# A change to a kernel

A Trainium2 kernel in raw Bass. Each change is traced through the code before it is run; then its result is given, and at the end why.

## The inputs

From the reference program:

~~~python
D_MODEL = 1024
BATCH = 1
SEQ = 512
DEPTH = 2
BLOCK_Q = 128
EPS = 1e-6
SB_HEADS = 8
SB_HEAD_DIM = 64
MLA_HEADS = 8
MLA_Q_LORA = 256
MLA_KV_LORA = 128
MLA_NOPE = 64
MLA_ROPE = 32
MLA_V = 64
ROPE_THETA = 10000.0
DSA_HEADS = 8
DSA_HEAD_DIM = 64
IDX_HEADS = 8
IDX_DIM = 32
TOPK_MAX = 256
REL_BUCKETS = 32
REL_MAX_DIST = 128
N_BRANCH = 3
BRANCH_WIDTH = 512
IN_SIZES = (SB_HEADS * SB_HEAD_DIM, SB_HEADS * SB_HEAD_DIM, SB_HEADS * SB_HEAD_DIM,
            MLA_Q_LORA, MLA_KV_LORA, MLA_ROPE,
            DSA_HEADS * DSA_HEAD_DIM, DSA_HEAD_DIM, DSA_HEAD_DIM,
            IDX_HEADS * IDX_DIM, IDX_DIM, IDX_HEADS,
            BRANCH_WIDTH, BRANCH_WIDTH, BRANCH_WIDTH,
            N_BRANCH * D_MODEL)
D_IN = sum(IN_SIZES)
kernel_name = 'hybrid_sb_mla_dsa_gated_block'
_gather_rows = jax.vmap(lambda a, i: a[i])
_drawn_inputs = setup_inputs
def setup_inputs(seed: int = 0) -> dict:
    key = jax.random.key(seed)
    ks = jax.random.split(key, 17)
    f32 = jnp.float32
    def nrm(k, shape, scale):
        return jax.random.normal(k, shape, f32) * scale
    def gain(k, shape):
        return 1.0 + 0.02 * jax.random.normal(k, shape, f32)
    x = jax.random.normal(ks[0], (BATCH, SEQ, D_MODEL), f32)
    offset = jax.random.randint(ks[1], (BATCH, 1), 0, 1024, dtype=jnp.int32)
    positions = offset + jnp.arange(SEQ, dtype=jnp.int32)[None, :]
    return {
        'x': x,
        'positions': positions,
        'norm_g': gain(ks[2], (DEPTH, D_MODEL)),
        'w_in': nrm(ks[3], (DEPTH, D_MODEL, D_IN), D_MODEL ** -0.5),
        'mla_q_norm_g': gain(ks[4], (DEPTH, MLA_Q_LORA)),
        'mla_kv_norm_g': gain(ks[5], (DEPTH, MLA_KV_LORA)),
        'mla_w_uq': nrm(ks[6], (DEPTH, MLA_Q_LORA, MLA_HEADS * (MLA_NOPE + MLA_ROPE)), MLA_Q_LORA ** -0.5),
        'mla_w_ukv': nrm(ks[7], (DEPTH, MLA_KV_LORA, MLA_HEADS * (MLA_NOPE + MLA_V)), MLA_KV_LORA ** -0.5),
        'mla_q_g': gain(ks[8], (DEPTH, MLA_NOPE + MLA_ROPE)),
        'mla_k_g': gain(ks[9], (DEPTH, MLA_NOPE + MLA_ROPE)),
        'dsa_q_g': gain(ks[10], (DEPTH, DSA_HEAD_DIM)),
        'dsa_k_g': gain(ks[11], (DEPTH, DSA_HEAD_DIM)),
        'rel_bias': nrm(ks[12], (REL_BUCKETS, DSA_HEADS), 0.5),
        'gate_b': nrm(ks[13], (DEPTH, N_BRANCH, D_MODEL), 0.02),
        'w_branch': nrm(ks[14], (DEPTH, N_BRANCH, BRANCH_WIDTH, D_MODEL), BRANCH_WIDTH ** -0.5),
        'w_out': nrm(ks[15], (DEPTH, D_MODEL, D_MODEL), D_MODEL ** -0.5),
    }
def setup_inputs(seed=0):
    import zlib
    import numpy as np
    out = dict(_drawn_inputs(seed))
    spreads = {}
    factors = {'norm_g': 3.956,
     'mla_q_norm_g': 8.0,
     'mla_kv_norm_g': 8.0,
     'mla_q_g': 8.0,
     'mla_k_g': 8.0,
     'dsa_q_g': 8.0,
     'dsa_k_g': 8.0,
     'gate_b': 8.0}
    for name, (base, spread) in spreads.items():
        noise = np.random.default_rng([zlib.crc32(name.encode()), seed]).standard_normal(out[name].shape)
        drawn = base * np.exp(spread * noise) if base else spread * noise
        out[name] = __import__('jax').numpy.asarray(drawn.astype(out[name].dtype))
    for name, factor in factors.items():
        out[name] = (out[name] * factor).astype(out[name].dtype)
    return out
~~~

## The kernel

This version passes the check below. Parts that the changes do not touch are left out, as marked.

~~~python
from contextlib import ExitStack
import math
import numpy as np
import concourse.bass as bass
from concourse import mybir
ALU = mybir.AluOpType
ACT = mybir.ActivationFunctionType
F32 = mybir.dt.float32
F32R = mybir.dt.float32r
BF16 = mybir.dt.bfloat16
I32 = mybir.dt.int32
AX_X = mybir.AxisListType.X
P = 128
D = 1024
S = 512
DEPTH = 2
KT = D // P
ST = S // P
HEADS = 8
HD = 64
NOPE, ROPE = 64, 32
QK = NOPE + ROPE
Q_LORA, KV_LORA = 256, 128
IDX_DIM = 32
# ... lines 25 to 36 left out
SLAB = 2 * P
# ... lines 38 to 52 left out
def constants():
# ... lines 54 to 57 left out
    ones = np.ones((P, P))
    per_head = (r[:, None] // HD == r[None, :] // HD) * 1.0
# ... lines 60 to 86 left out
SLABS = slab_plan()
NS = len(SLABS)
SLAB_NO = {n: i for i, n in enumerate(SLABS)}
RAW, RING = 2, 2
INDEX_UNITS = [(h, t) for h in range(HEADS) for t in range(1, ST)]
N_STICK = HEADS * ST
N_SOFT = 2 * HEADS * ST
S_RING, T_RING = 2, 2
# ... lines 95 to 97 left out
N_MLA = N_SOFT // 2
# ... lines 99 to 110 left out
SPLIT_AT = {4: "sa_k1", 5: "ds_q0", 9: "c_q", 11: "ds_q1", 14: "uq", 16: "ukv"}
CQ_SPLIT = 14
SEQ = (2, 3, 0, 1)
BIAS_OUT = 4
# ... lines 115 to 121 stand in the diff
        self.n, self.events = 0, {}
    def tick(self, *event, by=1):
        self.n += by
        self.events[self.layer.l, event] = self.n
        return self.sem, by
# ... lines 127 to 130 left out
    def at(self, *event):
        return self.of(self.layer.l, *event)
# ... lines 133 to 136 left out
def build(nc, x, positions, norm_g, w_in, q_norm_g, kv_norm_g, w_uq, w_ukv, mla_q_g, mla_k_g,
# ... lines 138 to 141 left out
    with ctx:
# ... lines 143 to 147 left out
        ctx.enter_context(nc.sbuf_tensor("arena", [P, arena_bytes // 4], F32))
        base = arena_base
        cursor = [base]
        def place(name, shape, dt, at=None):
            size = int(np.prod(shape[1:])) * (2 if dt == BF16 else 4)
            size = (size + 31) // 32 * 32
            if at is None:
                at = cursor[0]
                cursor[0] += size
                assert cursor[0] <= base + arena_bytes, (name, cursor[0] - base)
            return nc.alloc_sbuf_tensor_at(name, shape, dt, offset=at), at + size
        def sb(name, shape, dt=F32):
            return place(name, shape, dt)[0]
        mats = sb("mats", [P, N_MATS * P + 4])
        eye, suffix_f, all_later_f, ones, per_head, first_qk = (
# ... lines 163 to 166 left out
        big_eye = sb("big_eye", [P, P], BF16)
        causal = sb("causal", [P, P], BF16)
# ... lines 169 to 175 stand in the diff
        stat = sb("stat", [P, 64])
        x_sb = sb("x_sb", [P, ST, D])
        h_hi = sb("h_hi", [P, KT, S], F32R)
        h_lo = sb("h_lo", [P, KT, S], F32R)
        raw = sb("raw", [P, RAW, KT * SLAB])
        w_hi = sb("w_hi", [P, RING, KT * SLAB], F32R)
        w_lo = sb("w_lo", [P, RING, KT * SLAB], F32R)
# ... lines 183 to 192 left out
        sa_q_at = cursor[0]
        sa_q = sb("sa_q", [P, 4, S])
        sa_k = sb("sa_k", [P, 4, S])
        sa_v_at = cursor[0]
        sa_v = sb("sa_v", [P, ST, BW])
# ... lines 198 to 204 stand in the diff
        cq_hi = sb("cq_hi", [P, 2, S], F32R)
        cq_lo = sb("cq_lo", [P, 2, S], F32R)
        ckv_hi = sb("ckv_hi", [P, S], F32R)
        ckv_lo = sb("ckv_lo", [P, S], F32R)
# ... lines 209 to 214 left out
        q_sq, k_rs = norm_sq, norm_rs
        LAST_NORM = FILL[-1]
        tmp_at = cursor[0]
        soft3, at = place("soft", [P, 3, S], F32, tmp_at)
        sp_hi, at = place("sp_hi", [P, 2, STRIPS], F32R, at)
        gain_row = place("gain_row", [P, D], F32, at)[0]
        stick_a, end = place("stick_a", [P, 2, S], F32, at)
        probs, at = place("probs", [P, PR, S], F32, tmp_at)
        probs_even, at = place("probs_even", [P, STRIPS], F32, at)
        probs_odd, at = place("probs_odd", [P, ODD, S], F32, at)
        probs_dsa = place("probs_dsa", [P, 4, S], F32, tmp_at + PR * S * 4)[0]
        ix_q_hi, at = place("ix_q_hi", [P, 2, S], F32R, tmp_at)
        ix_q_lo, at = place("ix_q_lo", [P, 2, S], F32R, at)
        ix_k, at = place("ix_k_parts", [P, S], F32R, at)
        ix_relu, at = place("ix_relu", [P, 3, S], F32, at)
        ix_k_low, at = place("ix_k_low", [2 * IDX_DIM, S], F32R, at)
# ... lines 231 to 241 left out
        br_hi, at = place("br_hi", [P, 4, S], F32R, u_at)
        br_lo, at = place("br_lo", [P, 4, S], F32R, at)
        merged, at = place("merged", [P, KT, S], F32, at)
        assert at <= sa_v_at, (at, sa_v_at)
        gate, at = place("gate", [P, 4, S], F32, sa_v_at + 4 * S * 4)
        z_sig, at = place("z_sig", [P, 2, S], F32, at)
        m_lo, at = place("m_lo", [P, KT, S], F32R, at)
# ... lines 249 to 253 left out
        pos_f, at = place("pos_f", [P, S], F32, norm_at)
        edge, at = place("edge", [P, P], F32, at)
        step_f, at = place("step_w", [P, 32], F32, at)
        prev_f, at = place("prev_w", [P, 32], F32, at)
# ... lines 258 to 265 left out
        bank = [ctx.enter_context(nc.psum_tensor(f"bank{i}", [P, S], F32)) for i in range(8)]
# ... lines 267 to 272 left out
        setup_dve = signal("setup_dve")
# ... lines 274 to 279 left out
        gains_in = signal("gains_in")
# ... lines 281 to 290 left out
        dense = signal("dense")
        act_evac = signal("act_evac")
        dve_evac = signal("dve_evac")
        pool_work = signal("pool_work")
        norm_sum = signal("norm_sum")
# ... lines 296 to 314 left out
        logits = signal("logits")
        row_max = signal("row_max")
        probs_exp = signal("probs_exp")
        row_inv = signal("row_inv")
        probs_normed = signal("probs_normed")
# ... lines 320 to 331 left out
        gain_row_in = signal("gain_row_in")
# ... lines 333 to 339 stand in the diff
                dense_tiles += [f"g{n}_{4 * half + m}" for m in range(4)]
        TILE = {t: i for i, t in enumerate(dense_tiles)}
# ... lines 342 to 354 stand in the diff
                return branch, tile + "z"
            return dve_evac, tile
        def hslab(name, kt, a, b, hi=True, width=2 * P):
            t = w_hi if hi else w_lo
# ... lines 359 to 399 left out
        def column(e, signal, i, rows, src):
            e.dma_start(gains[rows, :, i:i + 1], src.rearrange("l (p o) -> p l o", o=1)).then_inc(*signal.tick(i, rows.start, by=16))
# ... lines 402 to 407 left out
        def _(sp_eng):
            e = sp_eng
            layer.l = 0
            def pieces(name, l):
                slot = raw[:, SLAB_NO[name] % RAW, :]
# ... lines 413 to 424 left out
                if name == "uq":
                    v = slot[:, 0:2 * 8 * P].rearrange("p (c h n) -> p c h n", c=2, h=HEADS)
                    src = w_uq[l].rearrange("(c p) (h n) -> p c h n", p=P, h=HEADS)
                    return [r for c in range(2) for r in (
                        (v[:, c, :, 0:QK], src[:, c, :, :]),
# ... lines 430 to 436 stand in the diff
                if name.startswith("up"):
# ... lines 438 to 486 left out
            def load_gains():
                with nc.allow_non_contiguous_dma(reason="one gain per partition, once"):
                    column(e, gains_in, 0, slice(0, P), kv_norm_g)
                    column(e, gains_in, 1, slice(0, P), q_norm_g[:, 0:P])
                    column(e, gains_in, 2, slice(0, P), q_norm_g[:, P:2 * P])
                    for i, g in ((5, dsa_q_g), (6, dsa_k_g)):
                        column(e, gains_in, i, slice(0, HD), g)
# ... lines 494 to 499 stand in the diff
                                        gate_b[ll, n].rearrange("(m p) -> p m", p=P)
                                        ).then_inc(*gains_in.tick("b", ll, n, by=16))
# ... lines 502 to 509 left out
            for layer.l in range(DEPTH):
                for name in SLABS[0 if layer.l else 6:SLAB_NO["ukv"] + 1]:
# ... lines 512 to 518 stand in the diff
                for j in range(DSA_STEPS):
# ... lines 520 to 536 left out
        def last_use(name):
# ... lines 538 to 541 left out
            if name == "ckv_dsk":
                return dense, ("ds_k",)
            if name in ("ix_q", "c_q"):
                return dense, (f"{name}1",)
# ... lines 546 to 552 stand in the diff
                return out_mm, (int(name[3]), int(name[5]), 1)
            if name[0] in "zg":
                return dense, (f"{name[0]}{name[1]}_{2 * int(name[3]) + 1}",)
            return dense, (f"{name[:-1]}{2 * int(name[-1]) + 1}",)
# ... lines 557 to 566 left out
        def split_hi(e, name, part=None):
# ... lines 568 to 572 left out
            e.copy(w_hi[:, s % RING, a:b], raw[:, s % RAW, a:b]).then_inc(*hi_ready.tick(name, part or 0))
        def split_lo(e, name, part=None):
# ... lines 575 to 577 left out
            e.tensor_tensor(w_lo[:, s % RING, a:b], raw[:, s % RAW, a:b],
                            w_hi[:, s % RING, a:b].bitcast(F32), ALU.subtract).then_inc(*lo_signal(name).tick(name))
        soft_units = ([("mla", h, t) for h in range(HEADS) for t in range(ST)]
                      + [("dsa", 2 * pair + o, t) for pair in range(HEADS // 2) for t in range(ST) for o in range(2)])
        def s_bank(u):
            return bank[2 + u % S_RING] if u < N_MLA else bank[(u - N_MLA) % 4]
        def t_bank(u):
            return bank[2 + S_RING + u % T_RING]
        def turned(u):
            br, h, t = soft_units[u]
            w = P * (t + 1)
            if br == "dsa":
# ... lines 590 to 593 left out
        def turned_before(u):
            br, h, t = soft_units[u]
# ... lines 596 to 609 left out
        def _(pe):
# ... lines 611 to 639 left out
            for layer.l in range(DEPTH):
# ... lines 641 to 644 left out
                    pe.wait_ge(*lo_signal(name).at(name))
# ... lines 646 to 652 stand in the diff
                    back = 2 if i < FIRST_GATE + 2 else 4
                    if i >= 2 and i not in (FIRST_GATE + 2, FIRST_GATE + 3):
                        sig, key = reader(dense_tiles[i - back])
                        pe.wait_ge(*sig.at(key))
                    return dbank(tile)
                def three(out_ap, terms, start=True, stop=True):
                    n = len(terms)
                    for i, (lh, ll, rh, rl) in enumerate(terms):
                        pe.matmul(out_ap, lh, rh, start=start and i == 0, stop=False)
                        pe.matmul(out_ap, lh, rl, start=False, stop=False)
                        mm = pe.matmul(out_ap, ll, rh, start=False, stop=stop and i == n - 1)
                    return mm
# ... lines 665 to 788 left out
                def norm(tile, weights, src, start=True, stop=True, k=P):
                    b = bank[3 if tile == LAST_NORM else NORM]
                    mm = pe.matmul(b[:, :], weights[0:k, :], src[0:k, :], start=start, stop=stop)
                    mm.then_inc(*norm_sum.tick(tile))
# ... lines 793 to 818 left out
                def pv_of(p):
                    for u, o, pair, kt, w in stick_units(p):
                        if o == 0:
                            pe.wait_ge(*prob_masked.at(u + 1))
                            if kt == ST - 1 and pair:
                                pe.wait_ge(*y_out["stick"].at(pair - 1))
                        h = 2 * pair + o
                        pe.matmul(bank[Y][HD * o:HD * o + HD, kt * P:S], sa_v[:, kt, h * HD:(h + 1) * HD],
                                  stick_a[:, o, 0:w], start=kt == ST - 1, stop=kt == 0,
                                  skip_group_check=True).then_inc(*pv_done.tick("stick", u))
                def fill(i, slot):
                    if (i, slot) in HALF_AT:
# ... lines 831 to 834 left out
                        mm = project(tile, name, a, P, part=part)
# ... lines 836 to 842 stand in the diff
                    if s >= T_RING:
# ... lines 844 to 850 stand in the diff
                        use("uq")
                        pe.wait_ge(*dve_evac.at("c_q1lo"))
# ... lines 853 to 871 stand in the diff
                        pe.wait_ge(*dve_evac.at("ds_v"))
                    elif tile == LAST_NORM:
                        pe.wait_ge(*stick_prob.at(N_STICK - 3))
                    elif k and tile != "c_q1":
                        pe.wait_ge(*act_evac.at(NORMED[k - 1] + "ln"))
                    pe.wait_ge(*act_evac.at(tile + "sq"))
# ... lines 878 to 881 left out
                    elif tile == "ds_k":
                        norm(tile, ones, norm_sq, k=HD)
                    else:
                        norm(tile, ones if tile == "c_kv" else per_head, norm_sq)
# ... lines 886 to 895 stand in the diff
                    if i == STEPS:
                        prep_q(0)
                    if 1 <= i <= STEPS:
                        suffix_of(i - 1)
                    if NORM_AT.get(i - 1) == "ds_k":
                        pe.wait_ge(*act_evac.at("ds_kln"))
# ... lines 902 to 917 left out
                def s_of(u):
                    br, h, t = soft_units[u]
                    b, w = s_bank(u), P * (t + 1)
                    q = slice(t * P, (t + 1) * P)
                    if u >= N_MLA + 4:
                        pe.wait_ge(*row_max.at(u - 4))
                    elif u >= N_MLA + 2:
                        pe.wait_ge(*probs_exp.at(N_MLA - 1 if u % 2 else N_MLA - 2))
                    elif u >= N_MLA:
                        pass
                    elif u >= S_RING:
                        pe.wait_ge(*probs_exp.at(u - S_RING))
                    else:
                        pe.wait_ge(*stick_prob.at(N_STICK - 1))
                    if br == "mla":
                        if t == 0:
# ... lines 934 to 940 stand in the diff
                        if h == 0 and t == 0:
                            pe.wait_ge(*dve_evac.at("ds_q3"))
                            pe.wait_ge(*topk.at("chosen", ST - 1))
                        r = slice(HD * (h % 2), HD * (h % 2) + HD)
                        pe.matmul(b[:, 0:w], ds_q[r, h // 2, q], ds_k[r, 0:w], start=True, stop=True)
                def chosen_of(u):
                    br, h, t = soft_units[u]
# ... lines 948 to 951 left out
                def t_of(u):
                    br, h, t = soft_units[u]
# ... lines 954 to 961 left out
                def av_of(odd):
                    br, h, t = soft_units[odd]
# ... lines 964 to 988 left out
                def mla_tail(i):
                    if i - T_LAG < N_MLA:
                        t_of(i - T_LAG)
                    if i - AV_LAG < N_MLA and soft_units[i - AV_LAG][1] % 2:
                        av_of(i - AV_LAG)
                for i in range(N_MLA):
                    s_of(i)
# ... lines 996 to 1015 stand in the diff
                    if j < DSA_STEPS:
# ... lines 1017 to 1087 left out
        def _(e):
            layer.l = 0
            def stats_of(s):
                sq, ln, rs = (stat[:, i + s:i + s + 1] for i in (0, 4, 8))
# ... lines 1092 to 1121 left out
            for layer.l in range(DEPTH):
                gain = gains[:, layer.l, :]
# ... lines 1124 to 1130 stand in the diff
                hi(2)
                def copy_sa(part, j):
                    e.wait_ge(*dense.at(f"{part}{j}"))
                    dst = sa_q if part == "sa_q" else sa_k
                    e.copy(dst[:, j, :], dbank(f"{part}{j}")[:, :]).then_inc(*act_evac.tick(f"{part}{j}"))
# ... lines 1136 to 1197 left out
                def rs_of(tile, n, dst, scale=1.0):
                    e.wait_ge(*norm_sum.at(tile))
                    e.activation(dst, bank[3 if tile == LAST_NORM else NORM][:, :], ACT.Ln, bias=stat[:, 60:61], scale=1.0 / n
                                 ).then_inc(*act_evac.tick(tile + "ln"))
                    e.wait_ge(*act_evac.at(tile + "ln"))
                    b = 0.0 if scale == 1.0 else stat[:, 61:62] if scale == HD ** -0.5 else stat[:, 62:63]
                    e.activation(dst, dst, ACT.Exp, scale=-0.5, bias=b).then_inc(*act_evac.tick(tile + "rs"))
                def sq_q(h):
                    e.wait_ge(*dense.at(f"qh{h}"))
                    if h:
                        e.wait_ge(*norm_sum.at(f"qh{h - 1}"))
                        e.wait_ge(*norm_sum.at(LAST_NORM))
                    else:
# ... lines 1211 to 1232 stand in the diff
                        e.wait_ge(*stick_clip.at(u))
                        e.activation(v, v, ACT.Exp).then_inc(*stick_exp.tick("exp", u))
                        e.wait_ge(*stick_exp.at("exp", u))
                        e.activation(v, v, ACT.Ln, bias=1.0).then_inc(*stick_exp.tick("ln", u))
# ... lines 1237 to 1262 left out
                    e.activation(norm_sq[r, :], dbank(tile)[r, :], ACT.Square).then_inc(*act_evac.tick(tile + "sq"))
# ... lines 1264 to 1317 left out
                def exp_of(u):
                    br, h, t = soft_units[u]
# ... lines 1320 to 1324 left out
                    e.activation(dst, s_bank(u)[:, 0:w] if br == "mla" else dst, ACT.Exp, bias=stat[:, 16 + u % 4:17 + u % 4],
                                 accum_out=stat[:, 20 + u % 4:21 + u % 4]).then_inc(*probs_exp.tick(u))
                def pair_out(br, pair, u):
                    e.wait_ge(*pv_done.at("soft", u))
                    e.copy(y[:, 4 + pair, :] if br == "mla" else y_dsa[:, pair, :], bank[Y][:, :]).then_inc(*y_out[br].tick(pair))
                for i in range(N_MLA):
# ... lines 1331 to 1338 stand in the diff
                    for s in ((0, 1), (2,), (3,))[i] if i < 3 else ():
                        e.wait_ge(*dense.at(f"v_b{s}"))
# ... lines 1341 to 1355 stand in the diff
                        pair = (j - DSA_AV) // ST - 1
                        pair_out("dsa", pair, N_MLA + 8 * pair + 7)
# ... lines 1358 to 1426 left out
        def _(e):
            layer.l = 0
            def xn_of(s):
                stats, mine = x_stat, dve_stat
                sq, r0, v, t, r = (stat[:, i + s:i + s + 1] for i in (0, 8, 24, 28, 12))
# ... lines 1432 to 1439 left out
                e.tensor_tensor(r, r0, t, ALU.mult).then_inc(*mine.tick("rms r", s))
# ... lines 1441 to 1444 left out
            def h_lo_of(s):
                for j in range(2):
                    e.wait_ge(*h_hi_done.at(s, j))
                    cols = (slice(None), slice(4 * j, 4 * j + 4), slice(s * P, (s + 1) * P))
                    e.tensor_tensor(h_lo[cols], turn_bank(s, j)[:, :].rearrange("p (k q) -> p k q", k=4),
# ... lines 1450 to 1455 stand in the diff
            hi_rows = slice(64, P)
# ... lines 1457 to 1477 left out
            for layer.l in range(DEPTH):
                gain = gains[:, layer.l, :]
# ... lines 1480 to 1486 left out
                top, low = slice(0, IDX_DIM), slice(IDX_DIM, 2 * IDX_DIM)
                e.tensor_copy(ix_k_low[top, :], dbank("k_pe")[top, :]).then_inc(*dve_evac.tick("ix_k hi"))
                e.tensor_scalar(norm_out[low, :], dbank("k_pe")[low, :], HEADS ** -0.5, None, ALU.mult
                                ).then_inc(*dve_evac.tick("ix_w rows"))
# ... lines 1491 to 1493 left out
                e.tensor_tensor(ix_k_low[low, :], dbank("k_pe")[top, :], ix_k_low[top, :].bitcast(F32), ALU.subtract
                                ).then_inc(*dve_evac.tick("ix_k"))
# ... lines 1496 to 1520 left out
                else:
# ... lines 1522 to 1534 left out
                    e.tensor_copy(sums_r[:, :], mats[:, P:3 * P]).then_inc(*setup_dve.tick("sums"))
                for u, (h, t) in enumerate(INDEX_UNITS):
# ... lines 1537 to 1542 left out
                    if layer.l and u == 16:
# ... lines 1544 to 1549 stand in the diff
                    if h == 0:
                        e.tensor_scalar(dst, src, wt, None, ALU.mult).then_inc(*score_sum.tick(u))
                    else:
                        e.wait_ge(*score_sum.at(u - 3))
                        e.scalar_tensor_tensor(dst, src, wt, dst, ALU.mult, ALU.add).then_inc(*score_sum.tick(u))
# ... lines 1555 to 1572 left out
                def normed(tile, dst, rs):
                    g = gain_of.get(tile, 5)
                    src = dst if tile == "c_q0" else dbank(tile)[:, :]
                    e.scalar_tensor_tensor(dst, src, gain[:, g:g + 1], rs, ALU.mult, ALU.mult).then_inc(*dve_evac.tick(tile))
                def head_q(h):
                    e.wait_ge(*act_evac.at(f"qh{h}rs"))
                    if h >= 2:
                        e.wait_ge(*logits.at(4 * (h - 2) + 3))
                    e.scalar_tensor_tensor(q_head[:, h % 2, :], dbank(f"qh{h}")[:, :], gain[:, 3:4], q_rs[:, :],
                                           ALU.mult, ALU.mult).then_inc(*dve_evac.tick(f"qh{h}"))
                    e.wait_ge(*dve_evac.at(f"qh{h}"))
# ... lines 1584 to 1594 stand in the diff
                        if p >= 2:
                            e.wait_ge(*sp_split.at(u - 4))
                        e.tensor_scalar(soft[u % 4][:, 0:w], bank[2 + u % 4][:, 0:w], STICK_SCALE, CLIP, ALU.mult, ALU.min
                                        ).then_inc(*stick_clip.tick(u))
                def no_less(p):
                    for u, o, pair, kt, w in stick_units(p):
                        v = soft[u % 4][:, 0:w]
                        e.wait_ge(*stick_exp.at("ln", u))
# ... lines 1603 to 1612 left out
                def norm_product(tile):
                    if tile == "c_q0":
                        return
                    e.wait_ge(*act_evac.at(tile + "rs"))
                    if tile == "c_kv":
                        normed(tile, norm_out[:, :], norm_rs[:, :])
                    elif tile == "ds_k":
                        top, low, b = slice(0, HD), slice(HD, P), dbank(tile)
# ... lines 1621 to 1631 left out
                def stick_out(pair):
                    e.wait_ge(*pv_done.at("stick", 8 * pair + 7))
                    e.tensor_copy(y[:, pair, :], bank[Y][:, :]).then_inc(*y_out["stick"].tick(pair))
                def first_rope():
                    rows, low_rows = slice(64, 96), slice(96, P)
                    e.wait_ge(*cos_done.at("sin"))
                    e.wait_ge(*gains_in.at("b", DEPTH - 1, 2))
# ... lines 1639 to 1650 stand in the diff
                        first_rope()
# ... lines 1652 to 1654 left out
                    if i == CQ_SPLIT:
                        for c in range(2):
                            e.wait_ge(*act_evac.at(f"cq_hi{c}"))
# ... lines 1658 to 1680 left out
                head_q(0)
# ... lines 1682 to 1687 stand in the diff
                    e.wait_ge(*probs_exp.at(u))
                    if u >= 4:
                        e.wait_ge(*probs_normed.at(u - 4))
# ... lines 1691 to 1696 left out
                    e.tensor_copy(turned(u), t_bank(u)[:, 0:w]).then_inc(*probs_t_ready["mla"].tick(u))
                for i in range(N_MLA):
                    br, h, t = soft_units[i]
# ... lines 1700 to 1709 left out
                    elif i < N_MLA - 1:
                        tt = i - (N_MLA - ST) + 1
                        r = slice(OFF[tt], OFF[tt] + P * (tt + 1))
                        e.wait_ge(*topk.at("replace", TOPK // 8 - 1, tt))
                        e.tensor_scalar(chosen[:, r], score[:, r], TAKEN, 1.0, ALU.is_equal, ALU.subtract
# ... lines 1715 to 1725 stand in the diff
                        w = P * (t + 1)
                        negated, top = stat[:, 16 + u % 4:17 + u % 4], stat[:, 12 + u % 4:13 + u % 4]
                        e.wait_ge(*logits.at(u))
                        e.wait_ge(*probs_exp.at(u - 4))
                        e.wait_ge(*bias_in[o][t].at(h))
                        e.wait_ge(*probs_turned.at(u - PR))
                        e.tensor_tensor_reduce(out=probs[:, u % PR, 0:w], in0=s_bank(u)[:, 0:w],
                                               in1=bias[:, o, OFF[t]:OFF[t] + w], scale=1.0, scalar=TAKEN,
                                               op0=ALU.add, op1=ALU.max, accum_out=top).then_inc(*row_max.tick("max", u))
# ... lines 1735 to 1818 left out
        def _(e):
# ... lines 1820 to 1862 left out
            for layer.l in range(DEPTH):
# ... lines 1864 to 1871 left out
                for i in range(STEPS + 1):
# ... lines 1873 to 1884 left out
                    if i == 2:
                        e.wait_ge(*act_evac.at("ckv_hi"))
# ... lines 1887 to 1900 stand in the diff
                        w = P * (soft_units[u][2] + 1)
                        e.wait_ge(*row_inv.at(u))
                        e.tensor_scalar(probs[:, u % PR, 0:w], probs[:, u % PR, 0:w], stat[:, 24 + u % 4:25 + u % 4], 1.0,
# ... lines 1904 to 1913 stand in the diff
                    layer.l -= 1
# ... lines 1915 to 1932 left out
~~~

## The check

Each version is built for the chip and then run in the instruction-level simulator with its race detector on. The run must end, and the outputs must be finite and agree with the reference within bounds. A version can fail by a data race, a semaphore race, a deadlock, NaN or inf, wrong values, a read of memory that it has not written, or a refusal by the build. The simulator fills memory that was never written with NaN and refuses most reads of bytes that still belong to an earlier tile.

## Change 1, to the kernel above

~~~diff
--- before.py
+++ after.py
@@ -115,7 +115,8 @@
 GROUPS = S // 16
 G_AT = {"k_pe": (0, 4), "ix_q0": (4, 8), "ix_q1": (8, 11), "sa_q0a": (11, 14), "sa_q0b": (14, 17), "sa_q1a": (17, 20),
         "sa_q1b": (20, 23), "sa_k0a": (23, 26), "sa_k0b": (26, 29), "sa_k1a": (29, 32)}
-N_GAINS = 7
+N_GAINS = 8
+K_RING = 4
 class Signal:
     def __init__(self, sem, name, known, layer):
         self.sem, self.name, self.known, self.layer = sem, name, known, layer
@@ -169,7 +170,7 @@
         take = sb("take", [P, 3 * P], F32R)
         cos_sin = sb("cos_sin", [P, S])
         k_rope = sb("k_rope", [P, S])
-        k_sq = sb("k_sq", [P, S])
+        k_pe_sq = sb("k_pe_sq", [P, S])
         gains = sb("gains", [P, DEPTH, N_GAINS + 3 * KT])
         sp_tail_at = cursor[0]
         sp_tail = sb("sp_tail", [P, S], F32R)
@@ -198,7 +199,8 @@
         tile_bytes = S * 4
         q_head = place("q_head", [P, 2, S], F32, sa_q_at)[0]
         q_rs = place("q_rs", [P, S], F32, sa_q_at + 2 * tile_bytes)[0]
-        k_head = place("k_head", [P, 2, S], F32, sa_q_at + 4 * tile_bytes)[0]
+        kp_sq = place("kp_sq", [P, S], F32, sa_q_at + 3 * tile_bytes)[0]
+        k_head = place("k_head", [P, K_RING, S], F32, sa_q_at + 4 * tile_bytes)[0]
         v_b = place("v_b", [P, ST, BW], F32, sa_v_at)[0]
         y_dsa = place("y_dsa", [P, 4, S], F32, sa_v_at)[0]
         lora_at = cursor[0]
@@ -333,7 +335,7 @@
         xn_ready = signal("xn_ready")
         dense_tiles = (["k_pe", "ix_q0"]
                        + ["sa_q0", "sa_q1", "sa_k0", "sa_k1"] + FILL
-                       + ["qh0"] + [f"{a}{h + d}" for h in range(HEADS) for a, d in (("kh", 1), ("qh", 1)) if h + d < HEADS])
+                       + ["qh0", "qh1"] + [t for p in range(1, HEADS // 2) for t in (f"kp{p}", f"qh{2 * p}", f"qh{2 * p + 1}")])
         for n in range(3):
             dense_tiles += [f"z{n}_{m}" for m in range(4)]
             for half in range(2):
@@ -342,13 +344,15 @@
         FIRST_GATE = TILE["z0_0"]
         GATE_RING = (FIRST_GATE % 2, 1 - FIRST_GATE % 2, 4, 5)
         def dbank(tile):
-            if tile in ("ix_q1", "kh0"):
+            if tile in ("ix_q1", "kp0"):
                 return bank[2]
             i = TILE[tile] - FIRST_GATE
             return bank[TILE[tile] % 2] if i < 0 else bank[GATE_RING[i % 4]]
         def reader(tile):
             if tile.startswith(("sa_q", "sa_k", "c_q0")):
                 return act_evac, tile
+            if tile.startswith("kp"):
+                return dve_evac, f"kh{2 * int(tile[2]) + 1}"
             if tile.startswith("g"):
                 return gate_sig, tile
             if tile.startswith("z"):
@@ -430,7 +434,9 @@
                         (v[:, c, :, QK:QK + 16], src[:, c, :, NOPE + 16:QK]),
                         (v[:, c, :, QK + 16:P], src[:, c, :, NOPE:NOPE + 16]))]
                 if name == "ukv":
-                    return [(slot[:, 0:HEADS * P], w_ukv[l])]
+                    src = w_ukv[l].rearrange("p (h n) -> p h n", h=HEADS)
+                    v = slot[:, 0:HEADS * P].rearrange("p (c h n) -> p c h n", c=2, h=HEADS)
+                    return [(v[:, c, :, :], src[:, :, c * HD:c * HD + HD]) for c in range(2)]
                 if name.startswith("sa_v"):
                     j = int(name[-1])
                     return [(v512, wl[:, 4 * j:4 * j + 4, COL["sa_v"]:COL["sa_v"] + BW])]
@@ -494,6 +500,7 @@
                         column(e, gains_in, i, slice(HD, P), g)
                     rope_column(e, gains_in, 3, mla_q_g)
                     rope_column(e, gains_in, 4, mla_k_g)
+                    column(e, gains_in, 7, slice(HD, P), mla_k_g[:, 0:NOPE])
                     for ll in range(DEPTH):
                         for n in range(3):
                             e.dma_start(gains[:, ll, N_GAINS + 8 * n:N_GAINS + 8 + 8 * n],
@@ -512,7 +519,7 @@
                     load(name)
                 load("z0_0")
                 load("z0_1")
-                e.wait_ge(*dense.at(f"kh{HEADS - 1}"))
+                e.wait_ge(*dense.at(f"qh{HEADS - 1}"))
                 if layer.l == 0:
                     for i in range(BIAS_OUT):
                         e.wait_ge(*last_stored(i))
@@ -546,7 +553,7 @@
             if name == "uq":
                 return dense, (f"qh{HEADS - 1}",)
             if name == "ukv":
-                return dense, (f"kh{HEADS - 1}",)
+                return dense, (f"kp{HEADS // 2 - 1}",)
             if name.startswith("up"):
                 return up_done, (8 * int(name[2]) + 4 * int(name[4]) + 3,)
             if name.startswith("out"):
@@ -646,7 +653,7 @@
                 def tile_bank(tile):
                     if tile == "ix_q1":
                         return dbank(tile)
-                    if tile == "kh0":
+                    if tile == "kp0":
                         pe.wait_ge(*stick_prob.at(N_STICK - 3))
                         return dbank(tile)
                     i = TILE[tile]
@@ -836,7 +843,7 @@
                         if part:
                             mm.then_inc(*dense.tick(tile))
                 uq = [w[:, SLAB_NO["uq"] % RING, 0:16 * P].rearrange("p (c h n) -> p c h n", c=2, h=HEADS) for w in (w_hi, w_lo)]
-                ukv = [w[:, SLAB_NO["ukv"] % RING, 0:HEADS * P].rearrange("p (h n) -> p h n", h=HEADS) for w in (w_hi, w_lo)]
+                ukv = [w[:, SLAB_NO["ukv"] % RING, 0:HEADS * P] for w in (w_hi, w_lo)]
                 def values_b(s):
                     b = t_bank(s)
                     q = slice(s * P, (s + 1) * P)
@@ -844,7 +851,7 @@
                         pe.wait_ge(*act_evac.at(f"v_b{s - T_RING}"))
                     else:
                         pe.wait_ge(*stick_prob.at(N_STICK - 1))
-                    three(b[:, :], [(ckv_hi[:, q], ckv_lo[:, q], ukv[0][:, :, NOPE:P], ukv[1][:, :, NOPE:P])]
+                    three(b[:, :], [(ckv_hi[:, q], ckv_lo[:, q], ukv[0][:, HEADS * NOPE:], ukv[1][:, HEADS * NOPE:])]
                           ).then_inc(*dense.tick(f"v_b{s}"))
                 def prep_q(h):
                     if h == 0:
@@ -853,19 +860,22 @@
                     b = tile_bank(f"qh{h}")
                     three(b[:, :], [(uq[0][:, c, h, :], uq[1][:, c, h, :], cq_hi[:, c, :], cq_lo[:, c, :]) for c in range(2)]
                           ).then_inc(*dense.tick(f"qh{h}"))
-                def prep_k(h):
-                    if h == 0:
+                def prep_k(p):
+                    if p == 0:
                         use("ukv")
-                    b = tile_bank(f"kh{h}")
-                    three(b[0:NOPE, :], [(ukv[0][:, h, 0:NOPE], ukv[1][:, h, 0:NOPE], ckv_hi[:, :], ckv_lo[:, :])]
-                          ).then_inc(*dense.tick(f"kh{h}"))
+                    b = tile_bank(f"kp{p}")
+                    two = slice(2 * p * NOPE, (2 * p + 2) * NOPE)
+                    three(b[:, :], [(ukv[0][:, two], ukv[1][:, two], ckv_hi[:, :], ckv_lo[:, :])]
+                          ).then_inc(*dense.tick(f"kp{p}"))
                 def norm_q(h):
                     pe.wait_ge(*act_evac.at(f"qh{h}sq"))
+                    if h >= 2:
+                        pe.wait_ge(*act_evac.at(f"qh{h - 1}ln" if h % 2 else f"kp{h // 2}ln"))
                     norm(f"qh{h}", first_qk, q_sq if h else soft[0])
-                def norm_k(h):
-                    pe.wait_ge(*act_evac.at(f"kh{h}sq"))
-                    pe.wait_ge(*act_evac.at(f"qh{h}ln"))
-                    norm(f"kh{h}", ones, k_sq, k=QK)
+                def norm_k(p):
+                    pe.wait_ge(*pool_work.at(f"kp{p}sq"))
+                    pe.wait_ge(*act_evac.at(f"qh{2 * p - 1 if p else 0}ln"))
+                    norm(f"kp{p}", per_head, kp_sq)
                 def norm_tile(tile):
                     k = NORMED.index(tile)
                     if tile == "ds_q0":
@@ -886,10 +896,10 @@
                 for i in range(STEPS + 2):
                     if i < STEPS:
                         z_of(i)
+                    if i >= 2:
+                        pv_of(i - 2)
                     if i == STEPS + 1:
                         norm_k(0)
-                    if i >= 2:
-                        pv_of(i - 2)
                     if NORM_AT.get(i) in EARLY:
                         norm_tile(NORM_AT[i])
                     fill(i, "a")
@@ -934,7 +944,7 @@
                             pe.wait_ge(*dve_evac.at(f"qh{h}rope"))
                             pe.wait_ge(*pool_work.at(f"kh{h}rope"))
                             pe.wait_ge(*dve_evac.at(f"kh{h}"))
-                        pe.matmul(b[:, 0:w], q_head[:, h % 2, q], k_head[:, h % 2, 0:w], start=True, stop=True)
+                        pe.matmul(b[:, 0:w], q_head[:, h % 2, q], k_head[:, h % K_RING, 0:w], start=True, stop=True)
                         mm = pe.matmul(b[:, w - P:w], big_eye[:, :], causal[:, :], start=False, stop=True, skip_group_check=True)
                         mm.then_inc(*logits.tick(u))
                     else:
@@ -996,20 +1006,18 @@
                     if i in (1, 2):
                         values_b(i + 1)
                     br, h, t = soft_units[i]
-                    if h + 1 < HEADS:
-                        if t == 0:
-                            prep_k(h + 1)
-                        if t == 2 and h + 2 < HEADS:
-                            prep_q(h + 2)
+                    if h % 2 == 0 and t == 0 and h + 2 < HEADS:
+                        prep_k(h // 2 + 1)
+                    if t == 2 and h + 2 < HEADS:
+                        prep_q(h + 2)
                     if i >= T_LAG:
                         t_of(i - T_LAG)
-                    if h + 1 < HEADS:
-                        if i == 0:
-                            norm_q(1)
-                        if t == 1:
-                            norm_k(h + 1)
-                        if t == 3 and h + 2 < HEADS:
-                            norm_q(h + 2)
+                    if i == 0:
+                        norm_q(1)
+                    if h % 2 == 0 and t == 2 and h + 2 < HEADS:
+                        norm_k(h // 2 + 1)
+                    if t == 3 and h + 2 < HEADS:
+                        norm_q(h + 2)
                     if i >= AV_LAG and soft_units[i - AV_LAG][1] % 2:
                         av_of(i - AV_LAG)
                 for j in range(DSA_STEPS + DSA_AV):
@@ -1124,7 +1132,8 @@
                 def hi(s, part=None):
                     split_hi(e, SLABS[s], part)
                 e.wait_ge(*dense.at("k_pe"))
-                e.activation(k_sq[64:96, :], dbank("k_pe")[64:96, :], ACT.Square).then_inc(*act_evac.tick("k_pe"))
+                e.activation(k_pe_sq[0:32, :], dbank("k_pe")[64:96, :], ACT.Square).then_inc(*act_evac.tick("k_pe low"))
+                e.activation(k_pe_sq[64:96, :], dbank("k_pe")[64:96, :], ACT.Square).then_inc(*act_evac.tick("k_pe"))
                 if layer.l == 0:
                     e.copy(k_rope[64:P, :], dbank("k_pe")[64:P, :]).then_inc(*act_evac.tick("k_pe raw"))
                     bias_copies(0, 2)
@@ -1211,22 +1220,22 @@
                         e.wait_ge(*sp_split.at(N_STICK - 4))
                     e.activation(q_sq[:, :] if h else soft[0], dbank(f"qh{h}")[:, :], ACT.Square
                                  ).then_inc(*act_evac.tick(f"qh{h}sq"))
-                def sq_k(h):
-                    e.wait_ge(*dense.at(f"kh{h}"))
-                    if h:
-                        e.wait_ge(*norm_sum.at(f"kh{h - 1}"))
-                    e.activation(k_sq[0:NOPE, :], dbank(f"kh{h}")[0:NOPE, :], ACT.Square).then_inc(*act_evac.tick(f"kh{h}sq"))
+                def sq_k(p):
+                    e.wait_ge(*dense.at(f"kp{p}"))
+                    if p:
+                        e.wait_ge(*norm_sum.at(f"kp{p - 1}"))
+                    e.activation(kp_sq[:, :], dbank(f"kp{p}")[:, :], ACT.Square).then_inc(*act_evac.tick(f"kp{p}sq"))
                 def rs_q(h):
                     if h:
                         e.wait_ge(*dve_evac.at(f"qh{h - 1}"))
                     rs_of(f"qh{h}", QK, q_rs[:, :], QK ** -0.5)
-                def rs_k(h):
-                    if h == 0:
+                def rs_k(p):
+                    if p == 0:
                         e.wait_ge(*dve_evac.at(NORMED[-2]))
                     else:
-                        e.wait_ge(*dve_evac.at(f"kh{h - 1}"))
-                        e.wait_ge(*pool_work.at(f"kh{h - 1}rope"))
-                    rs_of(f"kh{h}", QK, k_rs[:, :])
+                        e.wait_ge(*dve_evac.at(f"kh{2 * p - 1}"))
+                        e.wait_ge(*pool_work.at(f"kh{2 * p - 1}rope"))
+                    rs_of(f"kp{p}", QK, k_rs[:, :])
                 def softplus(p):
                     for u, o, pair, kt, w in stick_units(p):
                         v = soft[u % 4][:, 0:w]
@@ -1331,8 +1340,6 @@
                     if i > AV_LAG and (i - AV_LAG - 1) % 8 == 7:
                         pair_out("mla", (i - AV_LAG - 1) // 8, i - AV_LAG - 1)
                     br, h, t = soft_units[i]
-                    if i and t == 0 and h + 1 < HEADS:
-                        sq_k(h + 1)
                     if i == 1:
                         e.wait_ge(*dve_evac.at(LAST_NORM))
                     exp_of(i)
@@ -1341,15 +1348,16 @@
                         if s == 0:
                             e.wait_ge(*pv_done.at("stick", N_STICK - 1))
                         e.copy(v_b[:, s, :], t_bank(s)[:, :]).then_inc(*act_evac.tick(f"v_b{s}"))
-                    if h + 1 < HEADS:
-                        if i == 0:
-                            rs_q(1)
-                            sq_k(1)
-                        if t == 1:
-                            rs_k(h + 1)
-                        if t == 2 and h + 2 < HEADS:
+                    if i == 0:
+                        rs_q(1)
+                    if h + 2 < HEADS:
+                        if h % 2 == 0 and t == 0:
+                            sq_k(h // 2 + 1)
+                        if t == 2:
                             sq_q(h + 2)
-                        if t == 3 and h + 2 < HEADS:
+                        if h % 2 == 0 and t == 2:
+                            rs_k(h // 2 + 1)
+                        if t == 3:
                             rs_q(h + 2)
                 for j in range(DSA_STEPS + DSA_AV + 1):
                     if j >= DSA_AV + ST and (j - DSA_AV) % ST == 0:
@@ -1450,6 +1458,7 @@
                                     h_hi[cols].bitcast(F32), ALU.subtract).then_inc(*h_lo_done.tick(s, j))
             e.memset(step_f[:, :], 0.0).then_inc(*setup_dve.tick("z0"))
             e.memset(prev_f[:, :], 0.0).then_inc(*setup_dve.tick("steps_zero"))
+            e.memset(k_pe_sq[:, :], 0.0).then_inc(*setup_dve.tick("k_pe zero"))
             e.memset(stat[:, 60:61], EPS).then_inc(*setup_dve.tick("c0"))
             e.memset(stat[:, 61:62], math.log(HD ** -0.5)).then_inc(*setup_dve.tick("c1"))
             e.memset(stat[:, 62:63], math.log(QK ** -0.5)).then_inc(*setup_dve.tick("c2"))
@@ -1544,6 +1553,8 @@
                         e.wait_ge(*dve_evac.at("k_pe"))
                         e.tensor_tensor(k_rope[96:P, :], k_rope[64:96, :], norm_out[64:96, :], ALU.add).then_inc(*dve_evac.tick("kr1"))
                         e.tensor_tensor(k_rope[64:96, :], k_rope[64:96, :], norm_out[64:96, :], ALU.add).then_inc(*dve_evac.tick("kr"))
+                        e.wait_ge(*dve_evac.at("kr"))
+                        e.tensor_copy(k_rope[0:64, :], k_rope[64:P, :]).then_inc(*dve_evac.tick("kr low"))
                     w = P * (t + 1)
                     dst, src, wt = score[:, OFF[t]:OFF[t] + w], ix_relu[:, u % 3, 0:w], ix_w[:, t, h:h + 1]
                     e.wait_ge(*ix_relu_done.at(u))
@@ -1584,11 +1595,12 @@
                     qr = q_head[64:P, h % 2, :]
                     e.tensor_tensor(qr, qr, cos_sin[64:P, :], ALU.mult).then_inc(*dve_evac.tick(f"qh{h}rope"))
                 def head_k(h):
-                    e.wait_ge(*act_evac.at(f"kh{h}rs"))
-                    if h >= 2:
-                        e.wait_ge(*logits.at(4 * (h - 2) + 3))
-                    e.scalar_tensor_tensor(k_head[0:NOPE, h % 2, :], dbank(f"kh{h}")[0:NOPE, :], gain[0:NOPE, 4:5],
-                                           k_rs[0:NOPE, :], ALU.mult, ALU.mult).then_inc(*dve_evac.tick(f"kh{h}"))
+                    e.wait_ge(*act_evac.at(f"kp{h // 2}rs"))
+                    if h >= K_RING:
+                        e.wait_ge(*logits.at(4 * (h - K_RING) + 3))
+                    r, g = (slice(0, NOPE), 4) if h % 2 == 0 else (slice(HD, P), 7)
+                    e.scalar_tensor_tensor(k_head[0:NOPE, h % K_RING, :], dbank(f"kp{h // 2}")[r, :], gain[r, g:g + 1],
+                                           k_rs[r, :], ALU.mult, ALU.mult).then_inc(*dve_evac.tick(f"kh{h}"))
                 def clip(p):
                     for u, o, pair, kt, w in stick_units(p):
                         e.wait_ge(*stick_z.at(u))
@@ -1639,12 +1651,14 @@
                     e.tensor_scalar(cos_sin[64:P, :], ang[64:P, :], sign[64:P, :], None, ALU.mult).then_inc(*setup_dve.tick("cs"))
                     e.wait_ge(*setup_dve.at("cs"))
                     e.scalar_tensor_tensor(turns[rows, :], k_rope[low_rows, :], gain[low_rows, 4:5], cos_sin[low_rows, :],
-                                           ALU.mult, ALU.mult).then_inc(*dve_evac.tick("kr low"))
+                                           ALU.mult, ALU.mult).then_inc(*dve_evac.tick("kr2"))
                     e.scalar_tensor_tensor(k_rope[rows, :], k_rope[rows, :], gain[rows, 4:5], cos_sin[rows, :],
                                            ALU.mult, ALU.mult).then_inc(*dve_evac.tick("kr0"))
                     e.wait_ge(*dve_evac.at("kr0"))
                     e.tensor_tensor(k_rope[low_rows, :], k_rope[rows, :], turns[rows, :], ALU.add).then_inc(*dve_evac.tick("kr1"))
                     e.tensor_tensor(k_rope[rows, :], k_rope[rows, :], turns[rows, :], ALU.add).then_inc(*dve_evac.tick("kr"))
+                    e.wait_ge(*dve_evac.at("kr"))
+                    e.tensor_copy(k_rope[0:64, :], k_rope[64:P, :]).then_inc(*dve_evac.tick("kr low"))
                 for i in range(STEPS):
                     clip(i)
                     if layer.l == 0 and i == 1:
@@ -1682,6 +1696,7 @@
                 stick_out(3)
                 norm_product(LAST_NORM)
                 head_k(0)
+                head_k(1)
                 for n in range(4 * STEPS + 4, 4 * STEPS + 8):
                     topk_step(n)
                 def inverse(u):
@@ -1715,11 +1730,10 @@
                                         ).then_inc(*topk.tick("chosen", tt))
                     if i >= T_LAG:
                         turned_mla(i - T_LAG)
-                    if h + 1 < HEADS:
-                        if t == (0 if h else 1):
-                            head_q(h + 1)
-                        if t == 2:
-                            head_k(h + 1)
+                    if h + 1 < HEADS and t == (0 if h else 1):
+                        head_q(h + 1)
+                    if h % 2 and h + 1 < HEADS and t < 2:
+                        head_k(h + 1 + t)
                 inverse(N_MLA - 1)
                 for j in range(DSA_STEPS):
                     for u, o, h, t in dsa_units(j):
@@ -1887,14 +1901,21 @@
                         e.tensor_tensor(ckv_lo[:, :], norm_out[:, :], ckv_hi[:, :].bitcast(F32), ALU.subtract
                                         ).then_inc(*pool_work.tick("ckv_lo"))
                 def rope_k(h):
-                    e.wait_ge(*act_evac.at(f"kh{h}rs"))
-                    if h >= 2:
-                        e.wait_ge(*logits.at(4 * (h - 2) + 3))
-                    e.tensor_tensor(k_head[64:P, h % 2, :], k_rope[64:P, :], k_rs[64:P, :], ALU.mult
+                    r = slice(0, 64) if h % 2 == 0 else slice(64, P)
+                    e.wait_ge(*act_evac.at(f"kp{h // 2}rs"))
+                    if h >= K_RING:
+                        e.wait_ge(*logits.at(4 * (h - K_RING) + 3))
+                    e.tensor_tensor(k_head[64:P, h % K_RING, :], k_rope[r, :], k_rs[r, :], ALU.mult
                                     ).then_inc(*pool_work.tick(f"kh{h}rope"))
+                    e.wait_ge(*pool_work.at(f"kh{h}rope"))
+                def squares_k(p):
+                    e.wait_ge(*act_evac.at(f"kp{p}sq"))
+                    e.tensor_tensor(kp_sq[:, :], kp_sq[:, :], k_pe_sq[:, :], ALU.add).then_inc(*pool_work.tick(f"kp{p}sq"))
+                    e.wait_ge(*pool_work.at(f"kp{p}sq"))
                 e.wait_ge(*prob_masked.at(N_STICK - 1))
+                squares_k(0)
                 rope_k(0)
-                e.wait_ge(*pool_work.at("kh0rope"))
+                rope_k(1)
                 for i in range(N_SOFT + 1):
                     if i:
                         u = i - 1
@@ -1904,10 +1925,12 @@
                                         ALU.mult, ALU.mult).then_inc(*probs_normed.tick(u))
                     if i < N_SOFT:
                         br, h, t = soft_units[i]
-                        if br == "mla" and h + 1 < HEADS and t == 2:
+                        if br == "mla" and h + 2 < HEADS and h % 2 == 0 and t == 1:
                             e.wait_ge(*probs_normed.at(i - 1))
-                            rope_k(h + 1)
-                            e.wait_ge(*pool_work.at(f"kh{h + 1}rope"))
+                            squares_k(h // 2 + 1)
+                        if br == "mla" and h + 1 < HEADS and h % 2 and t < 2:
+                            e.wait_ge(*probs_normed.at(i - 1))
+                            rope_k(h + 1 + t)
                 if layer.l < DEPTH - 1:
                     layer.l += 1
                     lo(0)
~~~

### Trace

1. The hunks in the diff's order.
 - Constants: `N_GAINS` 7 to 8, `K_RING = 4`.
 - `k_sq` becomes `k_pe_sq`.
 - Places: `kp_sq` on the fourth tile from `sa_q_at`; `k_head` grows to four slots, tiles 4 to 7.
 - `dense_tiles`: seven `kh` tiles become `kp1..kp3`, with a new order.
 - `dbank`: `kp0` in `bank[2]`; `reader` maps `kp{p}` to `kh{2p+1}`.
 - `ukv` load: two pieces, all nope columns first, then all value columns.
 - Gains: column 7, rows 64:128.
 - Sync and `last_use`: waits on `qh7` and `kp3`.
 - PE: `tile_bank`, `ukv` views, `values_b`, `prep_k`, `norm_q`, `norm_k`, `pv_of` moved ahead of `norm_k(0)`, `k_head` slot `h % K_RING`, loop schedule.
 - ACT: two `k_pe` squares, `sq_k`, `rs_k`, schedule.
 - DVE: zeroing of `k_pe_sq`, `k_rope[0:64]` copies, `head_k`, an added `head_k(1)`, schedule.
 - Pool: `rope_k`, `squares_k`, schedule.

2. Weight layout. Slot columns 0:1024 are viewed as c=2, h=8, n=64. With c=0 they hold head h's nope weights at 64h, and with c=1 its values at 512+64h. `two` for p=3 is 384:512, and `ukv[0][:, HEADS * NOPE:]` is 512:1024. Output rows 0:64 are head 2p and rows 64:128 are head 2p+1. The shapes match `b[:, :]`. How `load` counts pieces is left out.

3. Squares and norm. Is anything in `kp_sq` short or doubled? `k_pe_sq` holds the 32 rope squares in rows 0:32 and again in 64:96, and zeros in 32:64 and 96:128 from the memset. `per_head` sums rows 0:64 and 64:128 separately, so each half gets 64+32 squares, and `rs_k` divides by `QK`. Values are right. The memset precedes the `c0` increment on the same semaphore. Also, DVE's `h_lo` work precedes the dense `k_pe` on which ACT waits, if the elided calls stand after the memsets, as the printed order suggests.

4. Gains and rope rows. `head_k` odd reads `gain[64:128, 7]`, written by the new `column` call; the "b" increments that `first_rope` awaits are issued later, and the total on `gains_in` includes it. The `k_rope[0:64]` copy waits for "kr", which follows "kr1", so both source halves are written. Even `rope_k` reads rows 0:64 of `k_rope` and `k_rs` and writes 64:128. These are SBUF operands with equal input starts. The Trainium skill does not say that GpSimd must write its input rows, so no fault is charged here.

5. Overlays. `k_head` slots 0..3 cover exactly the four tiles of `sa_k`, and `kp_sq` covers `sa_q[:, 3]`. The last stick logits reading those tiles are issued in `z_of(STEPS - 1)`. Writers wait on `kp0` products and what follows them. The call site of `prep_k(0)` is left out, so its place relative to `z_of(15)` is not shown; nothing printed contradicts a safe place.

6. Dense banks. The new tail from qh0 at index n is qh0 n, qh1 n+1, kp1 n+2, qh2 n+3, qh3 n+4, kp2 n+5, qh4 n+6, qh5 n+7, kp3 n+8, qh6 n+9, qh7 n+10. That is 11 tiles against 15, so the parity of `FIRST_GATE` is kept. qh3 waits for the reader of kp1, `kh3`; qh5 waits for `kh5`; qh7 for `kh7`. Each is the second and last DVE read of its pair. The ring is sound for p >= 1.

7. Deadlock in the ring? PE at i=6 (h=1, t=2) calls `prep_q(3)` and needs `kh3`. DVE makes it at i=5 (h=1, t=1), after `rs_k(1)` at ACT i=2, fed by `norm_k(1)` at PE i=2. That norm needs Pool's `squares_k(1)` at i=1, which needs `kp1` from PE i=0. Each link is behind no later one. In the middle, `norm_k(2)` at i=10 waits for `qh3ln`, issued by ACT at i=7. For the last pair, h=5 yields `head_k(6)` and `head_k(7)`. No cycle appears.

8. The NORM bank. `norm_q(2)` waits for `kp1ln`, `norm_q(3)` for `qh2ln`, and `norm_k(2)` for `qh3ln`. Each overwrites only after the preceding Ln. `norm_k(0)` waits for `qh0ln`. Pool's `squares_k(0)` stands behind `prob_masked.at(N_STICK - 1)`, whose suffix product was issued at i=STEPS, before `norm_k(0)` at STEPS+1.

9. `kp0` is outside `dense_tiles`. Who guards `bank[2]` after it? Its readers on DVE are now `head_k(0)`, rows 0:64, and `head_k(1)`, through `dbank(f"kp{h // 2}")[r, :]` with r = 64:128 and 512 columns. They increment `dve_evac` at `kh0` and then `kh1`.
 The next writer is `s_of(0)`: `s_bank(0)` is `bank[2 + 0 % 2]`, also `bank[2]`. Its matmul writes all 128 partitions, columns 0:128, with `start=True`.
 Its waits are `stick_prob.at(N_STICK - 1)`, `qh0rope`, pool `kh0rope` and `dve_evac.at("kh0")`. The branch is fully printed for u=0, t=0.

10. Could one of those imply `kh1`? `head_q(0)` precedes `head_k(0)` on DVE, so `qh0rope` is earlier than `kh0`. `kh0rope` comes from Pool, which waits for `kp0rs` and never for DVE's `kh1`. `stick_prob` is older. The printed i=0 body issues `s_of(0)` first, and the `reader("kp0")` mapping is never consulted, because `tile_bank("kp0")` returns early and no tile has `kp0` as its predecessor. With `dve_evac` one short of `kh1`, PE may start the logits.
 At that moment `head_k(1)` is the very next DVE instruction and reads columns 0:128 of rows 64:128 in the same bank. In the earlier kernel `kh0` was the only read of `bank[2]`, so the same wait sufficed.

11. This is a same-bank, same-quadrant pair of a TensorE write and a VectorE read. The Trainium skill's PSUM page says hardware does not arbitrate such a pair but raises a collision error. Issue order across PE and DVE gives nothing. Head 1's first keys could also be replaced by logits.

12. Ranking: the unordered `bank[2]` pair comes at the first MLA logits of layer 0, and no printed wait closes it on any schedule. Pair products, norms and ring slots otherwise trace clean. Elided PE lines before the loop would have to wait for `kh1` to save it, and none is indicated. The forecast is a data race between `s_of(0)` and `head_k(1)`.

Verdict before the run: it fails with a data race (chance of passing: 7 in 100).

### Result

The version failed with a data race.

~~~text
PsumBankConflict: PSUM bank conflict (core 0): PE WRITE(bank2) and the earlier DVE READ(bank2) both use PSUM bank 2, partitions 64-95, and nothing orders them: the earlier instruction is DVE instruction #407 and engine PE is only synchronized with DVE instructions through #406.
Prior Instruction I-11056 : DVE TensorScalarPtr wait:S[act_evac]>=47 out=[dt.float32@k_head_79_set+512:[[2048, 64], [1, 512]]] in=[dt.float32@bank2_set+32768:[[512, 64], [1, 512]], dt.float32@gains_57_set+4103:[[64, 64], [1, 1]], dt.float32@norm_rs_88_set+32768:[[512, 64], [1, 512]]] op0=AluOpType.mult reverse0=False op1=AluOpType.mult reverse1=False apply_transpose=False is_tensor_scalar_addr=False is_scalar_tensor_tensor=True is_tensor_tensor_scan=False negate_second_output=False  update:S[dve_evac]++1
Current Instruction I-2045 :  PE Matmult wait:S[dve_evac]>=30 out=[dt.float32@bank2_set:[[512, 128], [1, 128]]] in=[dt.float32@k_head_79_set:[[2048, 128], [1, 128]], dt.float32@q_head_76_set:[[1024, 128], [1, 128]]] start_tensor_calc=True stop_tensor_calc=True tile_size=(128, 128) tile_position=(0, 0) 
~~~

## Trying a fix

Steps 9 to 11 found this. DVE #407, waiting for `act_evac` 47, is `head_k(1)` reading `bank2` rows 64:128 into `k_head` slot 1. PE's `s_of(0)` waits only for `dve_evac` 30, `kh0`, which is #406; it must wait for `kh1`.

~~~diff
--- before.py
+++ after.py
@@ -944,5 +944,5 @@
                             pe.wait_ge(*dve_evac.at(f"qh{h}rope"))
                             pe.wait_ge(*pool_work.at(f"kh{h}rope"))
-                            pe.wait_ge(*dve_evac.at(f"kh{h}"))
+                            pe.wait_ge(*dve_evac.at(f"kh{max(h, 1)}"))
                         pe.matmul(b[:, 0:w], q_head[:, h % 2, q], k_head[:, h % K_RING, 0:w], start=True, stop=True)
                         mm = pe.matmul(b[:, w - P:w], big_eye[:, :], causal[:, :], start=False, stop=True, skip_group_check=True)
~~~

`s_of(0)` now waits for the second and last DVE read of `kp0`, which covers both quadrants. `head_k(1)` directly follows `head_k(0)`, needs the same `kp0rs` and no logits, so no deadlock should arise. Later pairs use the dense ring, whose readers already name the odd head, and no count or space changes. The remaining risk is a second fault at left-out call sites, such as `prep_k(0)` or the memset's order. Chance of passing: 84 in 100.

The patched version passed the check.

The run confirms that waiting for `kh1` orders the pair; the patched version was not run on a chip. The patch cures the fault and gives up only the overlap of the first logits with `head_k(1)`. "waits only for `dve_evac` 30" is too narrow: `stick_prob`, `qh0rope` and Pool's `kh0rope` are awaited too. "both quadrants" is loose: the second DVE read covers two of the tile's four, and the wait for `kh1` covers the first DVE read too, because `kh0` is incremented before it. No other place needs mending.

## Why change 1 failed

The deciding rule is on the Trainium skill's PSUM page: two engines on one bank and quadrant need ordering. By that page a chip does not arbitrate. If the accesses overlap in time it raises `PSUM_COLLISION` and the read can return wrong data, so a chip is exposed too. Before the change, the tile's only DVE reader was `kh0`, so the same wait was enough.

The trace in hindsight. The trace's forecast was right, and steps 9 and 10 decided it.

Step 10 is false in one clause: "`kh0` was the only read of `bank[2]`". ACT's `sq_k(0)` also read it in the earlier kernel, and `ix_q1` used that bank before. `kh0` was the only DVE read of that tile, and the ACT square precedes it through norm and `rs_k`.

Step 3 leaned on left-out calls for the memset order, and step 5 on the unseen call site of `prep_k(0)`. Step 12 assumed that unseen PE lines do not wait for `kh1`, and the message confirms this. The patched version passed with neither place touched, which suggests that both doubts are harmless in the simulator.

To carry over. When one PSUM tile is widened to serve two consumers, check the next writer of its bank against the last consumer's increment, above all for a tile whose bank is assigned outside the ring that `reader` guards.
